# A change to a kernel

A Trainium2 kernel in Tile. Each change is traced through the code before it is run; then its result is given, and at the end why.

## The reference

~~~python
import math
import jax, jax.numpy as jnp
from jax import lax
import numpy as np
D_MODEL = 1024
BATCH = 1
SEQ = 512
DEPTH = 1
MIX_WIDTH = D_MODEL
FNET_WIDTH = MIX_WIDTH // 2
FNET_GROUPS = 4
FNET_GROUP_DIM = FNET_WIDTH // FNET_GROUPS
HEAD_DIM = 64
N_Q_HEADS = (MIX_WIDTH - FNET_WIDTH) // HEAD_DIM
N_KV_HEADS = 2
GQA_GROUP = N_Q_HEADS // N_KV_HEADS
ATTN_WIDTH = N_Q_HEADS * HEAD_DIM
KV_WIDTH = N_KV_HEADS * HEAD_DIM
IN_WIDTH = FNET_WIDTH + ATTN_WIDTH + 2 * KV_WIDTH
D_FF = 2752
GRID_W = 64
AXIS_DIM = HEAD_DIM // 2
ROPE_THETA = 10000.0
Q_BLOCK = 128
EPS = 1e-6
kernel_name = "hybrid_fnet_gqa_axial_macaron_encoder"
def rms_norm(x, g):
    xf = x.astype(jnp.float32)
    y = xf * lax.rsqrt(jnp.mean(xf * xf, axis=-1, keepdims=True) + EPS)
    return (y * g.astype(jnp.float32)).astype(x.dtype)
def swiglu(h, w_gate, w_up, w_down):
    return (jax.nn.silu(h @ w_gate) * (h @ w_up)) @ w_down
def axial_rope_tables(seq):
    rows = seq // GRID_W
    row_idx = jnp.repeat(jnp.arange(rows, dtype=jnp.float32), GRID_W)
    col_idx = jnp.tile(jnp.arange(GRID_W, dtype=jnp.float32), rows)
    inv_freq = ROPE_THETA ** (-jnp.arange(0, AXIS_DIM, 2, dtype=jnp.float32) / AXIS_DIM)
    ang_r = row_idx[:, None] * inv_freq[None, :]
    ang_c = col_idx[:, None] * inv_freq[None, :]
    return jnp.cos(ang_r), jnp.sin(ang_r), jnp.cos(ang_c), jnp.sin(ang_c)
def rotate(x, cos, sin):
    half = x.shape[-1] // 2
    x1, x2 = x[..., :half], x[..., half:]
    c = cos[None, :, None, :].astype(x.dtype)
    s = sin[None, :, None, :].astype(x.dtype)
    return jnp.concatenate([x1 * c - x2 * s, x1 * s + x2 * c], axis=-1)
def apply_axial_rope(x, tables):
    cr, sr, cc, sc = tables
    return jnp.concatenate([rotate(x[..., :AXIS_DIM], cr, sr),
                            rotate(x[..., AXIS_DIM:], cc, sc)], axis=-1)
def fourier_mixer(hf, fnet_w, fnet_b):
    b, s, _ = hf.shape
    g = hf.reshape(b, s, FNET_GROUPS, FNET_GROUP_DIM).astype(jnp.float32)
    mixed = jnp.real(jnp.fft.fft2(g, axes=(1, 3), norm="ortho")).astype(hf.dtype)
    out = jnp.einsum('bsgc,gcd->bsgd', mixed, fnet_w) + fnet_b[None, None]
    return out.reshape(b, s, FNET_WIDTH)
def gqa_attention(q, k, v, q_norm, k_norm):
    b, s, _ = q.shape
    q = rms_norm(q.reshape(b, s, N_Q_HEADS, HEAD_DIM), q_norm)
    k = rms_norm(k.reshape(b, s, N_KV_HEADS, HEAD_DIM), k_norm)
    v = v.reshape(b, s, N_KV_HEADS, HEAD_DIM)
    tables = axial_rope_tables(s)
    q = apply_axial_rope(q, tables)
    k = apply_axial_rope(k, tables)
    scale = 1.0 / math.sqrt(HEAD_DIM)
    n_blocks = s // Q_BLOCK
    qb = q.reshape(b, n_blocks, Q_BLOCK, N_KV_HEADS, GQA_GROUP, HEAD_DIM)
    qb = jnp.moveaxis(qb, 1, 0)
    def attend_block(q_blk):
        scores = jnp.einsum('bqhgd,bkhd->bhgqk', q_blk, k).astype(jnp.float32) * scale
        p = jax.nn.softmax(scores, axis=-1).astype(v.dtype)
        return jnp.einsum('bhgqk,bkhd->bqhgd', p, v)
    o = lax.map(attend_block, qb)
    o = jnp.moveaxis(o, 0, 1)
    return o.reshape(b, s, ATTN_WIDTH)
def setup_inputs(seed: int = 0) -> dict:
    key = jax.random.key(seed)
    ks = jax.random.split(key, 20)
    D, F = D_MODEL, D_FF
    nrm = lambda k, shape, fan_in: jax.random.normal(k, shape, jnp.float32) * fan_in ** -0.5
    gain = lambda k, n: 1.0 + 0.05 * jax.random.normal(k, (n,), jnp.float32)
    return {
        "x": jax.random.normal(ks[0], (BATCH, SEQ, D), jnp.float32),
        "ffn1_norm": gain(ks[1], D),
        "ffn1_w_gate": nrm(ks[2], (D, F), D),
        "ffn1_w_up": nrm(ks[3], (D, F), D),
        "ffn1_w_down": nrm(ks[4], (F, D), F),
        "mix_norm": gain(ks[5], D),
        "w_in": nrm(ks[6], (D, IN_WIDTH), D),
        "fnet_w": nrm(ks[7], (FNET_GROUPS, FNET_GROUP_DIM, FNET_GROUP_DIM), FNET_GROUP_DIM),
        "fnet_b": 0.02 * jax.random.normal(ks[8], (FNET_GROUPS, FNET_GROUP_DIM), jnp.float32),
        "q_norm": gain(ks[9], HEAD_DIM),
        "k_norm": gain(ks[10], HEAD_DIM),
        "w_out": nrm(ks[11], (MIX_WIDTH, D), MIX_WIDTH),
        "ffn2_norm": gain(ks[12], D),
        "ffn2_w_gate": nrm(ks[13], (D, F), D),
        "ffn2_w_up": nrm(ks[14], (D, F), D),
        "ffn2_w_down": nrm(ks[15], (F, D), F),
        "final_norm": gain(ks[16], D),
    }
def reference(x, ffn1_norm, ffn1_w_gate, ffn1_w_up, ffn1_w_down, mix_norm, w_in,
              fnet_w, fnet_b, q_norm, k_norm, w_out, ffn2_norm, ffn2_w_gate,
              ffn2_w_up, ffn2_w_down, final_norm):
    for _ in range(DEPTH):
        x = x + 0.5 * swiglu(rms_norm(x, ffn1_norm), ffn1_w_gate, ffn1_w_up, ffn1_w_down)
        h = rms_norm(x, mix_norm)
        u = h @ w_in
        o0 = FNET_WIDTH
        o1 = o0 + ATTN_WIDTH
        o2 = o1 + KV_WIDTH
        f_out = fourier_mixer(u[..., :o0], fnet_w, fnet_b)
        a_out = gqa_attention(u[..., o0:o1], u[..., o1:o2], u[..., o2:], q_norm, k_norm)
        x = x + jnp.concatenate([f_out, a_out], axis=-1) @ w_out
        x = x + 0.5 * swiglu(rms_norm(x, ffn2_norm), ffn2_w_gate, ffn2_w_up, ffn2_w_down)
    return rms_norm(x, final_norm)
_drawn_inputs = setup_inputs
def setup_inputs(seed=0):
    import zlib
    import numpy as np
    out = dict(_drawn_inputs(seed))
    spreads = {}
    factors = {'fnet_b': 4.642, 'q_norm': 8.0, 'k_norm': 8.0, 'ffn2_norm': 3.19}
    for name, (base, spread) in spreads.items():
        noise = np.random.default_rng([zlib.crc32(name.encode()), seed]).standard_normal(out[name].shape)
        drawn = base * np.exp(spread * noise) if base else spread * noise
        out[name] = __import__('jax').numpy.asarray(drawn.astype(out[name].dtype))
    for name, factor in factors.items():
        out[name] = (out[name] * factor).astype(out[name].dtype)
    return out
~~~

## The kernel

This version passes the check below. Parts that the changes do not touch are left out, as marked.

~~~python
import concourse.bass as bass
import concourse.tile as tile
from concourse import mybir
from concourse._compat import with_exitstack
from concourse.masks import make_identity
F32 = mybir.dt.float32
F32R = mybir.dt.float32r
BF16 = mybir.dt.bfloat16
AF = mybir.ActivationFunctionType
ALU = mybir.AluOpType
AX = mybir.AxisListType
P = 128
S = 512
D = 1024
KD = D // P
F = 2752
NF = F // P
FT = F - NF * P
NC = 2 * NF + 1
HD = 64
EPS = 1e-6
WARM = 9
FURTHER = 36
FURTHER_IN = "f0", "f1", "f2", "f3"
ROOM = 64
FRONT, LOWER, NEAR = 16, -12, 4
ASIDE = 40
NS = 12
GROUPS1 = ((0, "t", 1, 2), range(3, 9), range(9, 15), range(15, 21))
# ... lines 30 to 35 stand in the diff
SKIP = 4
LAST = 3
CUT = 1, P // 2
HI_DVE = ("f0", "f1")
SWAP_DMA = ("q1", "q2", "q3")
ORDERED = {getattr(mybir.EngineType, e) for e in ("PE", "DVE", "Activation", "Pool", "SP")}
ORDER = """
wk.r wq2.r wq0.r wq1.r wk.h wk.l wv.r k.0 k.1 wq0.h k.2 wq0.l k.3 wq1.h k.4 k.5 k.6 k.7 n1.c k.sq q0.0 cos
wq2.h q0.1 k.pq q0.2 q0.3 n1.m k.rc f0.r q0.4 q0.5 k.s0 q0.6 wq2.l k.s1 q0.7 k.sw q0.sq q2.0 wq1.l kw kp wv.h
q0.pq q1.0 k.rs q0.rc q2.1 q1.1 q1.2 q0.s0 q1.3 km q1.4 q0.sw k0.0 wv.l k1.0 q1.5 q1.6 q0.rs q0.ah q0.bh k0.3
q1.7 k0.2 k1.1 q1.sq k1.3 k0.1 q2.2 wq3.r q2.3 q1.sw q0.al q0.s1 k1.2 v.0 q0.bl q2.4 s001 s002 q1.rc s011
wq3.h m001 s010 m011 pos q2.5 s013 v.1 q1.sd q2.6 m010 e011 q2.7 e001 m002 m013 wq3.l s012 e002 s000 e010
e013 v.2 m012 f1.r q2.sq q2.sw v.3 q1.rs f0.h q3.0 v.4 e012 s003 g01 g02 v.5 f3.r m003 q1.ah q1.pq q3.1 v.6
q2.sd m000 q3.2 n002 v.7 q1.bh n001 q1.s0 n012 q1.al e000 e003 q1.s1 q1.bl f1.h s103 n1.p q3.3 g00 q3.4 g03
q2.rc vt n000 q3.5 n003 vp m103 t000 f1.l vs t003 n011 f0.l n010 q3.6 e103 n013 q3.7 t001 h000 h001 t002
q2.rs q3.sw s101 l001 v.h f00.0 l000 f2.r h002 m101 s110 q2.bh s111 l002 v.l f02.0 m111 q2.bl q3.sq f2.h o0.r
f00.1 s100 e101 f00.u m110 m100 e111 t011 g11 q3.sd s112 v000 v001 m112 h003 q2.pq h011 f02.1 l003 l011 v002
s113 s102 q2.ah q2.s0 n101 q2.s1 e100 e110 v003 t010 n111 f02.e h010 m113 t012 q2.al m102 h012 e113 e102
q3.rc o00.c t013 g13 f03.0 e112 l010 f02.h g10 f2.l f03.1 f01.0 fw.r o1.r n103 n100 v010 s213 l012 q3.pq g12
h013 o00.a q3.rs n102 f01.1 m213 f3.h f01.u q3.s0 v011 s203 v012 l013 t100 e213 fw.h m203 n110 t101 h100 h101
t102 f3.l t103 v013 l100 f10.0 o01.c q3.ah f10.1 f03.e s210 l101 h102 o01.a f03.h e203 s202 n112 l102 g23
q3.bh s212 v100 m210 n113 n203 v101 m212 h103 e210 fw.l q3.s1 m202 f12.0 t113 f02.l f12.1 r0.h l103 f10.u
q3.al s201 t110 v102 s200 v103 o4.r e212 h113 r0.l f12.e f03.l t111 t112 n213 e202 m200 f11.0 h110 o10.c l110
o10.a f13.0 m201 o2.r h111 e200 f12.h e201 g20 s211 q3.bl o0.h g22 o3.r l111 n200 m211 s303 f11.1 e211 m303
f13.1 n202 map1 f11.u v110 o1.h o5.r l113 map0 o0.l h112 f13.e f12.l d00 s313 map0.h v111 g21 l112 e303
map0.l n201 m313 map1.h s301 d01 f13.h d0.h t200 n210 d10 m301 f13.l d11 h200 n212 d1.h v112 t201 d0.l v113
map1.l c0.s l200 h201 o6.r d1.l t203 o11.c l201 t202 c0.c c0.q c1.s o11.a h203 e313 e301 h202 s312 v200 l203
c0.o c1.c m312 v201 n211 l202 s310 s311 c1.q e312 t210 g33 c0.h t213 h210 o2.h d20 d21 d2.h v202 t211 c1.o
v203 m310 e310 l210 t212 h211 c1.h d30 m311 h212 o2.l s300 n303 d2.l l211 e311 v210 l212 d31 c2.c c0.l h213
v211 m300 l213 d3.h n313 s302 m302 g31 c2.s v212 e300 c1.l v213 y0.0 y2.0 e302 g30 c2.q o21.c d3.l g32 n311
y2.1 n310 n312 c3.s o1.l c2.o c2.h n302 n300 y0.1 y1.0 c3.c o21.a t311 c3.q o7.r o20.c n301 y1.1 t310 c2.l
y0.2 y2.2 h310 y1.2 c3.o t300 c3.h o20.a t302 t301 l310 h300 c3.l l300 h302 v310 y0.3 r1.h l302 h301 h311
l301 v300 y2.3 t312 l311 v301 t303 v311 h303 t313 h312 r1.l l303 l312 v302 h313 y0.4 v303 y0.5 v312 l313 v313
r2.h y1.3 o30.c y1.4 o31.c y2.4 o30.a o31.a r2.l y1.5 y0.6 r3.h r3.l y0.7 y2.5 o5.h y0.x y0.q y1.6 y1.7 y2.6
o5.l y2.7 y1.x y2.x y5.0 o3.h y5.1 o3.l o6.h y5.2 y2.q o6.l y5.3 y5.4 y3.0 y1.h y3.1 y5.5 y3.2 y2.h y1.l y3.3
y1.q y6.0 y5.6 y5.7 y6.1 y3.4 o4.h o4.l y5.x y3.5 y6.2 y3.6 y3.7 y1.a y0.h y4.0 y0.l y3.x y4.1 y6.3 y3.h y5.h
y4.2 y4.3 y2.l y6.4 o7.h y4.4 o7.l y6.5 y4.5 y4.6 y2.a y4.7 y6.6 y7.0 y3.q y6.7 y7.1 y7.2 y3.a y5.q y7.3 y4.x
y4.q y7.4 y3.l y4.a y5.a y5.l y6.x y7.5 y6.q y6.a y7.6 y6.h y7.7 y6.l y4.h y7.x y4.l y7.q y7.a y7.h y7.l
"""
def asf(ap):
    return ap.bitcast(F32)
@with_exitstack
def encoder(ctx, tc, A, out):
    nc = tc.nc
    cp = ctx.enter_context(tc.tile_pool(name="const", bufs=1))
    wp = ctx.enter_context(tc.tile_pool(name="weights", bufs=3))
    whole = cp.tile([P, FRONT + NS * KD * P + 2 * ROOM], F32R, name="ring")
    ring = whole[:, FRONT:]
    taken = []
    def room(pool, n):
        pool.tile([P, n // 4], F32, name=f"room{len(rooms)}")
        rooms.append(n)
    rooms = []
    room(cp, 192)
    tp = ctx.enter_context(tc.tile_pool(name="temps", bufs=2))
    pp = ctx.enter_context(tc.tile_pool(name="psum", bufs=8, space=bass.MemoryType.PSUM))
    def bank(name):
        return pp.tile([P, S], F32, tag="bank", name=name)
    gx = cp.tile([P, 4 * KD + KD * S], F32, name="gx")
    gains = gx[:, : 4 * KD].rearrange("p (n k) -> p n k", k=KD)
    xt = gx[:, 4 * KD :].rearrange("p (k s) -> p k s", s=S)
    x = [xt[:, k, :] for k in range(KD)]
    hh, hl = (
        [whole[:, k * KD * P + o * S + NEAR : k * KD * P + (o + 1) * S + NEAR] for k in range(KD)] for o in range(2)
    )
    def in_order():
        return tc.manual_schedule(engines={mybir.EngineType.PE, mybir.EngineType.SP})
    def run(steps):
        for _, f, a in steps:
# ... lines 105 to 115 left out
    def slot():
        i = next(i for i, t in enumerate(plain) if all(t is not q for q in taken))
        plain.append(plain.pop(i))
        return plain[-1]
    def weight_slots(n=KD, skip=0):
        c = slice(skip, skip + n * P)
# ... lines 122 to 126 left out
    def rest_by_dma(lo, hi, src):
        nc.scalar.activation(lo, asf(hi), AF.Copy, scale=-1.0)
        nc.gpsimd.dma_start(out=lo, in_=src, accum_op=ALU.add)
    def parts_of(n):
        return (slice(0, CUT[1]), slice(CUT[1], HALF)) if n == CUT[0] else (slice(0, HALF),)
    def weights(src, name, n=KD, raw=None, by_dma=False, skip=0):
# ... lines 133 to 136 left out
        else:
            nc.scalar.copy(hi[:, :n, :], raw[:, :n, :])
# ... lines 139 to 143 left out
    def turned(ap):
        return ap.rearrange("p (a b c) -> p b a c", b=4, c=4)
    def product(ps, whi, wlo, mhi, mlo, first, last, cut=False, turn=False):
        if turn:
            ps, mhi, mlo = turned(ps), turned(mhi), turned(mlo)
            for a, b in ((whi, mhi), (whi, mlo), (wlo, mhi)):
                nc.tensor.matmul(ps, a, b, start=first and b is mhi and a is whi, stop=last and a is wlo)
            return
        nc.tensor.matmul(ps, whi, mhi, start=first, stop=False)
        for t in parts_of(CUT[0]) if cut else (slice(0, ps.shape[-1]),):
            nc.tensor.matmul(ps[:, t], whi, mlo[:, t], start=False, stop=False)
        nc.tensor.matmul(ps, wlo, mhi, start=False, stop=last)
    class Norm:
# ... lines 157 to 164 left out
            self.scale_low(k)
        def scale_high(self, k, by=None):
            g = gains[:, self.n, k : k + 1]
            if by:
                by.tensor_scalar(out=hh[k], in0=x[k], scalar1=g, scalar2=None, op0=ALU.mult)
            else:
                nc.scalar.activation(hh[k], x[k], AF.Copy, scale=g)
        def scale_low(self, k):
            g = gains[:, self.n, k : k + 1]
            nc.vector.scalar_tensor_tensor(
                out=hl[k], in0=x[k], scalar=g, in1=asf(hh[k]), op0=ALU.mult, op1=ALU.subtract
            )
        def square(self, k, t=slice(0, S)):
            sq = self.acc if k == 0 else tp.tile([P, S], F32, tag="sq", name=f"sq{self.n}_{k}_{t.start}")
            nc.scalar.activation(sq[:, t], x[k][:, t], AF.Square)
            return sq
        def sums(self, k):
            sq = self.square(k)
            if k:
                nc.vector.tensor_tensor(out=self.acc, in0=self.acc, in1=sq, op=ALU.add)
        def add(self, k):
            self.scale(k)
            self.sums(k)
        def column(self, parts, c0=0, c1=4):
            ps = bank(f"ss{self.n}_{c0}")
            for c in range(c0, c1):
                self.sum(ps, c, parts)
            self.mean(ps, c0, c1)
            self.power(c0, c1)
        def sum(self, ps, c, parts, first=True, last=True, **how):
            for i, p in enumerate(parts):
                nc.tensor.matmul(
                    ps[:, 2 * c : 2 * c + 2], p[:, c * P : (c + 1) * P], ones,
                    start=first and i == 0, stop=last and i == len(parts) - 1, **how,
                )
        def mean(self, ps, c0, c1):
            cs = slice(c0, c1)
            nc.vector.tensor_scalar(
                out=self.ms[:, cs], in0=ps[:, 0:8].rearrange("p (c t) -> p c t", t=2)[:, cs, 0],
                scalar1=1.0 / D, scalar2=EPS, op0=ALU.mult, op1=ALU.add,
            )
        def power(self, c0, c1):
            cs = slice(c0, c1)
            nc.gpsimd.tensor_tensor(out=self.r[:, cs], in0=self.ms[:, cs], in1=mhalf[:, cs], op=ALU.pow)
        def turn(self, ps, c):
            r = self.r[:, c : c + 1].to_broadcast([P, P])
            nc.tensor.transpose(ps[:, c * P : (c + 1) * P], r, ident)
        def row(self, c0=0, c1=4):
            ps = bank(f"rp{self.n}_{c0}")
            for c in range(c0, c1):
                self.turn(ps, c)
            t = slice(c0 * P, c1 * P)
            nc.scalar.copy(self.rb[:, t], ps[:, t])
            return ps
        def rows(self, c0, c1):
            pss = [bank(f"rp{self.n}_{c0}{i}") for i in range(2)]
            for ps in pss:
                for c in range(c0, c1):
                    self.turn(ps, c)
            t = slice(c0 * P, c1 * P)
            nc.scalar.copy(self.rb[:, t], pss[1][:, t])
            return pss[0]
    def ffn(norm, after, wgu, wd, wdt, groups, opening, closing):
        n_ = norm.n
        n_plain = len(groups[0])
        with tc.tile_pool(name=f"act{n_}", bufs=1) as ap, tc.tile_pool(name=f"sums{n_}", bufs=2) as sp:
# ... lines 231 to 237 stand in the diff
                where[j] = free.pop(0)
                return where[j]
            own, shared = slots[:KD], slots[KD:]
            tw = [
                ring[:, 3 * i * KD * P + ASIDE : 3 * i * KD * P + ASIDE + PLACES * LAST * P]
                .rearrange("p (m c) -> p m c", c=LAST * P) for i in range(2)
            ]
            def gate(c, between={}, by_dma=False):
                whi, wlo = weights(wgu[c], f"gu{n_}_{c}", by_dma=by_dma)
                ps = bank(f"gu{n_}_{c}")
                for k in range(KD):
                    between.get(k, int)()
                    product(ps, whi[:, k, :], wlo[:, k, :], hh[k], hl[k], k == 0, k == KD - 1, turn=True)
                return ps
            def tail_weights():
                raw = wp.tile([P, D], F32, tag="raw", name=f"rawt{n_}")
                nc.sync.dma_start(out=raw[0:FT], in_=wdt)
                nc.sync.dma_start(out=raw[FT:P], in_=wdt)
                thi = slot()
                plain.insert(0, plain.pop())
                nc.scalar.copy(thi, raw)
                for i in range(2):
                    c = slice(i * S, (i + 1) * S)
                    wt.append(tp.tile([P, S], F32R, tag="sq", name=f"wt{n_}_{i}"))
                    nc.scalar.copy(wt[i][0:FT], asf(thi[0:FT, c]))
                    lows(wt[i][FT:P], raw[FT:P, c], thi[FT:P, c])
            part = {n: rt[:, i] for i, n in enumerate(("b11", "b22", "b21", "t1", "t2", "t3", "t4"))}
            def operands(rp, i0, i1):
                for i in range(i0, i1):
                    b = sp.tile([P, 4, HALF], F32, tag="raw_g", name=f"b{n_}_{i}")
                    for o, k in ((0, i), (2, i + KH)):
                        nc.vector.scalar_tensor_tensor(
                            out=b[:, o : o + 2].rearrange("p a b -> p (a b)"), in0=x[k],
                            scalar=gains[:, norm.n, k : k + 1], in1=rp, op0=ALU.mult, op1=ALU.mult,
                        )
                    b12, b11, b22, b21 = (b[:, o] for o in range(4))
                    t = sp.tile([P, 4, HALF], F32, tag=("s12", "s34")[i % 2], bufs=1, name=f"t{n_}_{i}")
# ... lines 275 to 281 stand in the diff
                        else:
                            rest_by_dma(l, h, src)
            def back(ts):
                plain[:] = [t for t in plain if all(t is not q for q in ts)]
            def take():
                taken.append((own or shared).pop(0))
                return taken[-1]
            def give(*ts):
                for t in ts:
                    taken[:] = [q for q in taken if q is not t]
                    (shared if any(t is q for q in slots[KD:]) else own).append(t)
            def prepare(j):
                g = sp.tile([P, KD * P], F32, tag="raw_g", name=f"raw_g{n_}_{j}")
                u = wp.tile([P, KD * P], F32, tag="raw", name=f"raw_u{n_}_{j}")
                for t, c in ((g, 2 * j), (u, 2 * j + 1)):
                    nc.sync.dma_start(out=t.rearrange("p (a b) -> p a b", b=P), in_=wgu[c])
                a11, a12, a21, a22 = g[:, :S], g[:, S:], u[:, :S], u[:, S:]
                s12 = sp.tile([P, 2 * S], F32, tag="s12", bufs=1, name=f"s12_{n_}_{j}")
                s34 = sp.tile([P, 2 * S], F32, tag="s34", bufs=1, name=f"s34_{n_}_{j}")
                w = {}
                def both(names, src):
                    hi, lo = (take() for _ in range(2))
                    nc.scalar.copy(hi, src)
                    lows(lo, src, hi)
                    for i, n in enumerate(names):
                        w[n] = tuple(t[:, i * S : (i + 1) * S] for t in (hi, lo))
                    w[max(names, key=USES.index), "slots"] = hi, lo
                def single(n, src):
                    t = take()
                    hi, lo = t[:, :S], t[:, S:]
                    nc.scalar.copy(hi, src)
                    lows(lo, src, hi)
                    w[n] = hi, lo
                    w[n, "slots"] = (t,)
                def combine(out, a, b, op):
                    nc.vector.tensor_tensor(out=out, in0=a, in1=b, op=op)
                return w, [
                    (both, ("a11", "a12"), g),
                    (combine, s12[:, :S], a21, a22, ALU.add),
                    (combine, s12[:, S:], s12[:, :S], a11, ALU.subtract),
                    (both, ("s1", "s2"), s12),
                    (single, "a22", a22),
                    (combine, s34[:, :S], a11, a21, ALU.subtract),
                    (combine, s34[:, S:], a12, s12[:, S:], ALU.subtract),
                    (both, ("s3", "s4"), s34),
                ]
# ... lines 328 to 383 stand in the diff
                        del banks[j]
                for s in range(7 * len(js)):
                    i, n = divmod(s, 7)
                    if n == 2 and i:
                        step(js[i - 1], done[i - 1][0], 9)
                    if n == 0 and i + 1 < len(js):
                        done.append(prepare(js[i + 1]))
                        ahead = list(done[-1][1])
                    if n != 2:
                        step(js[i], done[i][0], n)
                    if i + 1 < len(js):
                        for _ in range(PIECES[n]):
                            f, *a = ahead.pop(0)
                            f(*a)
                return lambda: step(js[-1], done[-1][0], 9)
            def down(d, group, gi):
                js = [j for j in group if j != "t"]
                src, halves_ = wd[d][:, js[0] : js[-1] + 1, :], closing and gi == len(groups) - 1 and d >= KD - LAST
                raw = raws[d] = raw_tile(src, f"dn{n_}_{d}_{gi}", len(js))
                whi, wlo = weights(src, "", len(js), raw, skip=SKIP if halves_ else 0)
                if halves_:
                    token_weights(d, js)
                w = wt[d // 4][:, d % 4 * P : (d % 4 + 1) * P]
                def steps(ps, t):
                    for i, j in enumerate(group):
                        h, l = (at[:, where[j], o, t] for o in range(2))
                        first, last = i == 0, i == len(group) - 1
                        turn = t == every
                        if j == "t":
                            o, h, l = (turned(p) if turn else p for p in (ps[:, t], h, l))
                            nc.tensor.matmul(o, w, h, start=first, stop=False)
                            nc.tensor.matmul(o, w, l, start=False, stop=last)
                        else:
                            k = j - js[0]
                            cut = first and d == KD - LAST and t == slice(0, HALF)
                            product(ps[:, t], whi[:, k, :], wlo[:, k, :], h, l, first, last, cut, turn)
                        yield
                return steps
            def token_weights(d, group):
                c = slice((d - KD + LAST) * P, (d - KD + LAST + 1) * P)
                hi, lo = (t[:, : len(group), c] for t in tw)
                raw = raws[d][:, : len(group)]
                nc.scalar.activation(hi, raw, AF.Copy, scale=0.5)
                nc.vector.scalar_tensor_tensor(
                    out=lo, in0=raw, scalar=0.5, in1=asf(hi), op0=ALU.mult, op1=ALU.subtract
                )
            def by_tokens(ps, c, group):
                t = slice(c * P, (c + 1) * P)
                for i in range(LAST):
                    nc.tensor.matmul(
                        ps[:, i * P : (i + 1) * P], x[KD - LAST + i][:, t], ident, is_transpose=True,
                        start=i == 0, stop=False, skip_group_check=True,
                    )
                for j in group:
                    h, l = (at[:, where[j], o, t] for o in range(2))
                    whi, wlo = (w[:, j - group[0]] for w in tw)
                    for a, b in ((h, whi), (l, whi), (h, wlo)):
                        nc.tensor.matmul(
                            turned(ps[:, : LAST * P]), a, turned(b), start=False, stop=j == group[-1] and b is wlo,
                            skip_group_check=True,
                        )
                    yield
            def finished(c):
                return sp.tile([P, D], F32, tag="raw_g", name=f"y{c}")
            def residual(d, ps, t):
                nc.vector.scalar_tensor_tensor(
                    out=x[d][:, t], in0=ps[:, t], scalar=0.5, in1=x[d][:, t], op0=ALU.mult, op1=ALU.add
                )
            every = slice(0, S)
            for gi, group in enumerate(groups):
# ... lines 454 to 457 left out
                else:
# ... lines 459 to 461 left out
                    pss = dict(enumerate(opening(gate, lambda: norm.column([norm.acc]), lambda: row.append(norm.row()))))
                    back(lent[:2])
                    due, parts, left = [*pss, "t"], list(range(KH)), range(2 * len(pss), 2 * n_plain)
                    pss["t"] = [gate(2 * NF)]
                    tail_weights()
                    for i, c in enumerate(left):
                        pss.setdefault(c // 2, []).append(gate(c, by_dma=i in (1,) if n_ else i > 0))
                        if due:
                            j = due.pop(0)
                            evacuate(at[:, place(j)], n_, pss[j], norm)
                        if c % 2 and c != left[-1]:
                            due.append(c // 2)
                        while len(parts) * len(left) > (len(left) - 1 - i) * KH:
                            o = parts.pop(0)
                            operands(row[0], o, o + 1)
                    def rest():
                        evacuate(at[:, place(n_plain - 1)], n_, pss[n_plain - 1], norm)
                def added(d, ps):
                    residual(d, ps, every)
                    if last:
                        (after.sums if closing else after.add)(d)
                    if ahead:
                        f, *a = ahead.pop(0)
                        f(*a)
                waiting, downs = [], []
                for d in range(KD):
# ... lines 488 to 495 left out
                    ps = bank(f"dn{n_}_{d}_{gi}")
                    while len(downs) < min(d + 1 + (0 if gi or not n_ else 2), KD):
                        downs.append(down(len(downs), group, gi))
                    steps = downs[d](ps, every)
                    for _ in range(len(group) - (last and d < 2)):
                        next(steps)
# ... lines 502 to 511 left out
                    for d_, ps, steps in waiting:
                        for _ in steps:
                            pass
                        added(d_, ps)
# ... lines 516 to 521 left out
    def evacuate(at, n_, pss, norm):
        g = tp.tile([P, S], F32, tag="g", name=f"g{n_}p")
        u = tp.tile([P, S], F32, tag="u", name=f"u{n_}p")
        h, l = at[:, 0], at[:, 1]
        if len(pss) == 2:
# ... lines 527 to 530 left out
            nc.scalar.copy(h, u)
            lows(l, u, h)
        else:
            o, p = slice(FT, P), slice(0, FT)
# ... lines 535 to 537 left out
            nc.scalar.copy(h[o], u[o])
            nc.scalar.copy(h[p], u[o])
            lows(l[o], u[o], h[o])
            nc.scalar.copy(l[p], asf(l[o]))
    raws = [wp.tile([P, 2, 4, P], F32, tag="raw", name=f"raw_first{i}") for i in range(KH)]
# ... lines 543 to 545 left out
    busy = bank("busy")
    for _ in range(WARM):
# ... lines 548 to 559 left out
    for i in range(1, KH):
        load_x(i + 1)
        nc.sync.dma_start(out=raws[i], in_=A["first"][i - 1])
# ... lines 563 to 572 left out
    def opening1(gate, column, row):
        pss = [bank(f"gu0_{c}") for c in range(4)]
        ws = []
        def highs(i, k):
            n0.scale_high(k, None if k else nc.vector)
            hi, _ = ws[i]
            for c in (slice(0, 2), slice(2, 4)) if k == 0 else (slice(0, 4),):
                nc.scalar.copy(hi[:, k % 2, c], raws[i][:, k % 2, c])
# ... lines 581 to 583 left out
        def products(k):
            hi, lo = ws[k // 2]
            passes = [(c, w, m) for w, m in ((hi, hh), (hi, hl), (lo, hh)) for c in range(4)]
            for n, (c, w, m) in enumerate(passes):
# ... lines 588 to 591 left out
                nc.tensor.matmul(
                    turned(pss[c]), w[:, k % 2, c], turned(m[k]), start=k == 0 and m is hh and w is hi,
# ... lines 594 to 596 left out
        def sums():
            ss.append(bank("ss0"))
            for c in range(4):
                n0.sum(ss[0], c, [n0.acc])
        with tc.manual_schedule(engines={mybir.EngineType.Activation, mybir.EngineType.DVE}):
# ... lines 602 to 616 left out
            weight_lows(KH - 1, KD - 1)
# ... lines 618 to 624 left out
    with tc.tile_pool(name="mix", bufs=1) as mp, tc.tile_pool(name="mixt", bufs=1) as mt:
        room(mp, 96)
        kst = [[mp.tile([P, S], F32R, name=f"ks{v}{o}") for o in range(2)] for v in range(2)]
# ... lines 628 to 630 left out
        part = [near[:, NEAR + i * S : NEAR + (i + 1) * S] for i in range(16)]
        eh, el = ([[part[4 * n + 2 * h + i].rearrange("p (a b) -> p a b", a=2) for i in range(2)] for h in range(2)] for n in range(2))
# ... lines 633 to 652 left out
        spare, held = [bank(f"mix{i}") for i in range(8)], {}
# ... lines 654 to 661 left out
        def weight_ops(name, src, n=KD):
# ... lines 663 to 666 left out
            def _():
                ws[name] = hi, lo = tuple(weight_slots())
                if name in FURTHER_IN:
                    i = next(i for i, t in enumerate([slots[KD], slots[KD + 2], more[0]]) if t is plain[-2])
                    assert plain[-1] is [slots[KD + 1], slots[KD + 3], more[1]][i]
                    ws[name] = hi, lo = further(*((ring, KD, 0), (ring, KD + 2, 1), (more_tile, 0))[i])
                (nc.vector.tensor_copy if name in HI_DVE else nc.scalar.copy)(hi[:, :n, :], raws[name][:, :n, :])
# ... lines 674 to 678 left out
        def project_ops(c, name):
            weight_ops(f"w{name}", A["wins"][c])
            def step(k):
                if k == 0:
                    banks[name] = bank_for(name, {"v": 1, "k": 3, "q0": 3}.get(name, 2))
                whi, wlo = ws[f"w{name}"]
                product(banks[name], whi[:, k, :], wlo[:, k, :], hh[k], hl[k], k == 0, k == KD - 1, turn=True)
            for k in range(KD):
                op(f"{name}.{k}")(lambda k=k: step(k))
        def rope_ops(name, g):
# ... lines 689 to 721 left out
            def _():
                r, sw = rots[name], swaps[name]
                nc.vector.tensor_tensor(out=sw, in0=sw, in1=sin, op=ALU.mult)
                nc.vector.tensor_tensor(out=r, in0=r, in1=sw, op=ALU.add)
        def heads_ops(name, t):
# ... lines 727 to 734 left out
            def _():
                pq = banks[f"pq{name}"].rearrange("p (c t e) -> p c t e", c=4, t=2)
                nc.vector.tensor_reduce(out=v, in_=pq, axis=AX.X, op=ALU.add)
                read(f"pq{name}")
                nc.vector.tensor_tensor(out=v, in0=v, in1=er, op=ALU.add)
# ... lines 740 to 743 left out
        def query_ops(t):
# ... lines 745 to 747 left out
            def _():
                qa[t] = part[8 + t]
                nc.scalar.copy(qa[t][0:HD], rots[name][0:HD])
# ... lines 751 to 754 left out
            def _():
                qb[t] = part[12 + t]
                nc.scalar.copy(qb[t][HD:P], rots[name][HD:P])
# ... lines 758 to 760 left out
        kw = tp.tile([P, 4, 2, HD], F32, tag="wide", bufs=1, name="kw")
        def key_ops():
# ... lines 763 to 777 left out
            for v in range(2):
                own = slice(v * HD, (v + 1) * HD)
                oth = slice((1 - v) * HD, (2 - v) * HD)
                h1, h2 = kst[v]
                op(f"k{v}.0")(lambda own=own, h1=h1: nc.scalar.copy(h1[own], rots["k"][own]))
                op(f"k{v}.1")(lambda own=own, oth=oth, h1=h1: lows(h1[oth], rots["k"][own], h1[own]))
                op(f"k{v}.2")(lambda own=own, oth=oth, h2=h2: nc.scalar.copy(h2[oth], rots["k"][own]))
                op(f"k{v}.3")(lambda own=own, h1=h1, h2=h2: lows(h2[own], rots["k"][own], h1[own]))
        @op("vt")
        def _():
            rots["v"] = tp.tile([P, S], F32, tag="g", name="vt")
            nc.scalar.copy(rots["v"], banks["v"])
# ... lines 790 to 805 left out
        op("v.h")(lambda: nc.scalar.copy(vst[:, :, :, 0, :], values()))
# ... lines 807 to 813 left out
        def fproject_ops(h, c):
            cs = slice(c * P, (c + 1) * P)
            def half(i):
# ... lines 817 to 819 left out
                whi, wlo = fweights(2 * h + i)
                for a in range(4):
                    k = 4 * i + a
                    nc.tensor.matmul(ps, hh[k][:, cs], whi[:, a, :], start=k == 0, stop=False)
                    nc.tensor.matmul(ps, hl[k][:, cs], whi[:, a, :], start=False, stop=False)
                    nc.tensor.matmul(ps, hh[k][:, cs], wlo[:, a, :], start=False, stop=k == KD - 1)
# ... lines 826 to 836 left out
            def _():
                fes[h, c] = e = tp.tile([P, 2, 256], F32, tag="g", name=f"fe{h}{c}")
                for o, how in ((0, ALU.add), (1, ALU.subtract)):
# ... lines 840 to 843 left out
            op(f"f{h}{c}.h")(lambda: nc.scalar.copy(eh[h][c - 2], fes[h, c]))
# ... lines 845 to 847 left out
        def fold_ops(t):
            @op(f"map{t}")
            def _():
                banks[f"map{t}"] = bank_for(f"map{t}")
                whi, wlo = (w[:, :4, :].rearrange("p a b -> p (a b)") for w in ws["fw"])
                product(banks[f"map{t}"], chan[:, 2 * t, :], chan[:, 2 * t + 1, :], whi, wlo, True, True)
            op(f"map{t}.h")(lambda: nc.scalar.copy(mapw[t][0], banks[f"map{t}"]))
# ... lines 855 to 858 left out
        def position_ops(g):
            gs = slice(g % 2 * P, (g % 2 + 1) * P)
            dh, dl = hh[2 + g % 2], hl[2 + g % 2]
            name = f"d{g}"
            def add(w, m, t, order=lambda ps: ps):
                ps, first = banks[name], not started
                started.append(t)
                nc.tensor.matmul(
                    order(ps[:, t]), w, m, start=first, stop=len(started) == 12, skip_group_check=True
                )
            started = []
            def sums(o):
                if not started:
                    banks[name] = bank_for(name, 1)
                for i in range(2):
                    h, l = (e[g // 2][i][:, o, gs] for e in (eh, el))
                    t, m = (slice(256, 512), sins) if o else (slice(0, 258), coss)
                    if o and i == 0:
                        add(h, turned(both), slice(0, S), turned)
                        add(l, turned(both), slice(0, S), turned)
                    else:
                        add(h, m[0][i], t)
                        add(l, m[0][i], t)
                    add(h, m[1][i], t)
            op(f"{name}0")(lambda: sums(0))
            op(f"{name}1")(lambda: sums(1))
            op(f"{name}.h")(lambda: nc.scalar.copy(dh, banks[name]))
# ... lines 886 to 890 left out
        def channel_ops(g):
            gs = slice(g * P, (g + 1) * P)
# ... lines 893 to 902 left out
            def _():
                fos[g, 0] = mt.tile([P, 256], F32, tag="fq", name=f"fq{g}")
                nc.scalar.copy(fos[g, 0], banks[f"ps{g}"][:, 0:256])
                read(f"ps{g}")
            @op(f"c{g}.o")
            def _():
# ... lines 909 to 911 left out
                nc.vector.tensor_scalar(
                    out=o[:, 0:257:256], in0=pc[:, 0:257:256], scalar1=b, scalar2=None, op0=ALU.add
                )
                for out, how in ((o[:, 1:256], ALU.add), (o[:, 257:512], ALU.subtract)):
                    nc.vector.scalar_tensor_tensor(out=out, in0=pc[:, 1:256], scalar=b, in1=q[:, 1:256], op0=ALU.add, op1=how)
                read(f"pc{g}")
            op(f"c{g}.h")(lambda: nc.scalar.copy(mh[g], fos[g, 1]))
            op(f"c{g}.l")(lambda: lows(ml[g], fos[g, 1], mh[g]))
        prob, parts, pts, outs, pair, zs, zps, sps, mxs = {}, {}, {}, {}, {}, {}, {}, {}, {}
        def score_ops(t, b, c):
# ... lines 922 to 924 left out
            def _():
                q = (qa, qb)[b][t][:, c * P : (c + 1) * P]
                sps[n] = bank_for(f"s{n}")
                nc.tensor.matmul(turned(sps[n]), q, turned(kst[b][0]), start=True, stop=False)
                nc.tensor.matmul(turned(sps[n]), q, turned(kst[b][1]), start=False, stop=True)
# ... lines 930 to 943 left out
        def turn_ops(t, b, kc):
# ... lines 945 to 951 left out
            def _():
                ph = mt.tile([P, S], F32R, tag="ph", bufs=3, name=f"ph{n}")
                nc.scalar.copy(ph, pts[n])
# ... lines 955 to 968 left out
        def attended_ops(t, b, kc):
            n = f"{t}{b}{kc}"
            @op(f"v{n}")
            def _():
# ... lines 973 to 975 left out
                for i, p in enumerate(parts[n]):
                    nc.tensor.matmul(turned(outs[t, b]), w, turned(p), start=kc == 0 and i == 0, stop=kc == 3 and i == 1)
            if kc < 3:
                return
            own = slice(b * HD, (b + 1) * HD)
            @op(f"o{t}{b}.c")
            def _():
                if t not in pair:
                    pair[t] = tp.tile([P, S], F32, tag="u", name=f"oo{t}")
                nc.scalar.copy(pair[t][own], outs[t, b][HD:P])
            @op(f"o{t}{b}.a")
            def _():
                o = pair[t][own]
                nc.vector.tensor_tensor(out=o, in0=outs[t, b][0:HD], in1=o, op=ALU.add)
                read(f"o{t}{b}")
        def result_ops(t):
            op(f"r{t}.h")(lambda: nc.scalar.copy(qa[t], pair[t]))
            op(f"r{t}.l")(lambda: lows(qb[t], pair[t], qa[t]))
        def output_ops(d):
            weight_ops(f"o{d}", A["wo"][d])
            name = f"y{d}"
            def step(k):
                if k == 0:
                    banks[name] = bank_for(name)
                whi, wlo = ws[f"o{d}"]
                m = (mh[k], ml[k]) if k < 4 else (qa[k - 4], qb[k - 4])
                product(banks[name], whi[:, k, :], wlo[:, k, :], *m, k == 0, k == KD - 1, turn=True)
# ... lines 1003 to 1005 left out
            def _():
                nc.vector.tensor_tensor(out=x[d], in0=banks[name], in1=x[d], op=ALU.add)
# ... lines 1008 to 1013 left out
            if d:
                op(f"{name}.a")(lambda: nc.vector.tensor_tensor(out=n2.acc, in0=n2.acc, in1=sqs[name], op=ALU.add))
        for c, n in enumerate(("k", "q0", "q1", "q2", "q3", "v")):
# ... lines 1017 to 1047 left out
        def _():
            nc.vector.tensor_reduce(out=n1.ms, in_=banks["ss"].rearrange("p (c e) -> p c e", c=4), axis=AX.X, op=ALU.add)
            read("ss")
            nc.vector.tensor_scalar(out=n1.ms, in0=n1.ms, scalar1=1.0 / D, scalar2=EPS, op0=ALU.mult, op1=ALU.add)
# ... lines 1052 to 1064 left out
    first, rest = out[0].rearrange("p (k s) -> p k s", s=HALF), out[1].rearrange("p (c n) -> p c n", n=D)
    def finish_half():
        t = slice(0, HALF)
        pr = n3.row(0, 2)
        for ks in (0, 1), (4, 5), (2, 3), (6, 7):
            if ks[0] in by_pool:
                for k in ks:
                    nc.gpsimd.tensor_tensor(out=x[k][:, t], in0=x[k][:, t], in1=n3.rb[:, t], op=ALU.mult)
                    nc.scalar.dma_start(out=first[:, k], in_=x[k][:, t])
            else:
                block = slice(ks[0], ks[-1] + 1)
                y = xt[:, block, t]
                nc.vector.tensor_tensor(out=y, in0=y, in1=pr[:, t].unsqueeze(1).to_broadcast(list(y.shape)), op=ALU.mult)
                nc.sync.dma_start(out=first[:, block], in_=y)
    def gained(k, t=slice(0, S)):
        nc.scalar.activation(x[k][:, t], x[k][:, t], AF.Copy, scale=gains[:, 3, k : k + 1])
    def closing(downs, residual, by_tokens, finished):
        n, fewer = LAST * P, KD - LAST
        gt = tp.tile([P, S], F32, tag="wide", bufs=1, name="gt")[:, :n]
# ... lines 1084 to 1086 left out
        t0 = slice(0, HALF)
        for d, steps in downs:
            ps = bank(f"last{d}0")
            for _ in steps(ps, t0):
                pass
            residual(d, ps, t0)
            sq = n3.square(d, t0)
            nc.vector.tensor_tensor(out=n3.acc[:, t0], in0=n3.acc[:, t0], in1=sq[:, t0], op=ALU.add)
            gained(d, t0)
        turned = []
        squares = tp.tile([P, 4, 2], F32, tag="z", bufs=2, name="squares")[:, :, 0]
        def inverse(c, ps, z=None):
            sq = tp.tile([P, S], F32, tag="sq", name=f"sqt{c}")
            cs = slice(c, c + 1)
            nc.scalar.activation(sq[:, :n], ps[:, :n], AF.Square, scale=D**-0.5, accum_out=squares[:, cs])
            if c == 3:
                sums = bank("ss3_3")
                n3.sum(sums, c, [n3.acc])
                n3.mean(sums, c, c + 1)
                for a, b in (0, 3), (3, fewer):
                    pt = bank(f"xt{a}")
                    for k in range(a, b):
                        nc.tensor.transpose(pt[:, (k - a) * P : (k - a + 1) * P], x[k][:, c * P :], ident)
                    turned.append((a, pt[:, : (b - a) * P]))
            nc.vector.tensor_tensor(out=squares[:, cs], in0=squares[:, cs], in1=n3.ms[:, cs], op=ALU.add)
# ... lines 1112 to 1114 left out
        def finish(c, ps):
            t = slice(c * P, (c + 1) * P)
            pr = bank(f"rp3_{c}")
# ... lines 1118 to 1126 left out
        def finish_last(z):
# ... lines 1128 to 1130 left out
            for a, ps in turned:
                c = slice(n + a * P, n + a * P + ps.shape[-1])
# ... lines 1133 to 1136 left out
        for c in (2, 3):
            ps = bank(f"last{c}")
            for i, _ in enumerate(by_tokens(ps, c)):
                if (c, i) == (2, 2):
                    n3.column([n3.acc], 0, 2)
                    sums = bank("ss3_2")
# ... lines 1143 to 1189 left out
def _layout(i):
    import numpy as np
    def first(w):
        return w[:4].reshape(4, P, KH, 2, P).transpose(2, 1, 3, 0, 4)
# ... lines 1194 to 1214 left out
    return {
# ... lines 1216 to 1219 left out
        "first": first(wgu1)[1:],
        "first0": first(wgu1)[0].transpose(1, 0, 2, 3),
# ... lines 1222 to 1232 left out
def kernel(**inputs):
# ... lines 1234 to 1243 left out
    out = nc.dram_tensor("out_y", (2, P, KD * HALF), F32, kind="ExternalOutput").ap()
# ... lines 1245 to 1249 left out
    halves = [y[0].reshape(P, KD, HALF).transpose(2, 1, 0).reshape(HALF, D)]
# ... lines 1251 to 1255 left out
~~~

## The check

Each version is built for the chip and then run in the instruction-level simulator with its race detector on. The run must end, and the outputs must be finite and agree with the reference within bounds. A version can fail by a data race, a semaphore race, a deadlock, NaN or inf, wrong values, a read of memory that it has not written, or a refusal by the build. The simulator fills memory that was never written with NaN and refuses most reads of bytes that still belong to an earlier tile. Tile gives a tile its slot at its first write; tiles of one tag take their slots in the order in which the code first writes them, while other ready work may be reordered; a deadlock over slots is found when the kernel is built.

## Change 1, to the kernel above

~~~diff
--- before.py
+++ after.py
@@ -30,6 +30,8 @@
 GROUPS2 = ((0, "t", 1), range(2, 8), range(8, 14), range(14, 21))
 PLACES = 7
 HALF = S // 2
+WIDE = ('a12', 'a22')
+FULL = "a12",
 USES = "a11", "a12", "s1", "s2", "s4", "s3", "a22"
 PIECES = (0, 2, 2, 0, 2, 1, 1)
 KH = KD // 2
@@ -231,7 +233,7 @@
             room(ap, 128)
             acts = ap.tile([P, PLACES * 2 * S + ROOM], F32R, name=f"at{n_}")
             at = acts[:, FRONT + LOWER : FRONT + LOWER + PLACES * 2 * S].rearrange("p (n a b) -> p n a b", a=2, b=S)
-            rt = ap.tile([P, 7, 2, KH, HALF], F32R, name=f"rt{n_}")
+            rt = ap.tile([P, 7, KH, 2, HALF], F32R, name=f"rt{n_}")
             wt, raws = [], {}
             free, where = list(range(PLACES)), {}
             def place(j):
@@ -275,7 +277,7 @@
                     for o, (p, q) in enumerate(((b12, b11), (b22, t[:, 0]), (b22, b12), (b21, t[:, 1]))):
                         nc.vector.tensor_tensor(out=t[:, o], in0=p, in1=q, op=ALU.subtract)
                     for src, c in ((b[:, 1:], slice(0, 3)), (t, slice(3, 7))):
-                        h, l = rt[:, c, 0, i], rt[:, c, 1, i]
+                        h, l = rt[:, c, i, 0], rt[:, c, i, 1]
                         nc.scalar.copy(h, src)
                         if src is t or i < (1 if n_ else 2):
                             lows(l, src, h)
@@ -328,56 +330,71 @@
             def seven(js, done):
                 done = [done]
                 banks = {}
-                count = iter(range(84 * len(js)))
                 def multiply(ps, wn, on, w, first):
-                    (whi, wlo), (mhi, mlo) = w[wn], (part[on][:, i] for i in range(2))
+                    (whi, wlo), t0 = w[wn], slice(0, HALF)
                     for i in range(KH):
-                        ks = slice(i * P, (i + 1) * P)
-                        for o, (a, b) in enumerate(((whi, mhi), (whi, mlo), (wlo, mhi))):
-                            for t in parts_of(next(count)):
+                        ks, m = slice(i * P, (i + 1) * P), part[on][:, i].rearrange("p a b -> p (a b)")
+                        start, stop = first and i == 0, i == KH - 1
+                        if wn in WIDE and (i or wn in FULL):
+                            nc.tensor.matmul(turned(ps), whi[:, ks], turned(m), start=start, stop=False, skip_group_check=True)
+                        else:
+                            for o in range(2):
+                                t = slice(o * HALF, (o + 1) * HALF)
                                 nc.tensor.matmul(
-                                    ps[:, t], a[:, ks], b[:, i, t], start=first and i == 0 and o == 0,
-                                    stop=i == KH - 1 and o == 2, skip_group_check=not first,
+                                    ps[:, t if wn in WIDE else t0], whi[:, ks], m[:, t],
+                                    start=start and o == 0 or wn in WIDE and o == 1, stop=False, skip_group_check=True,
                                 )
+                        nc.tensor.matmul(
+                            ps[:, :HALF], wlo[:, ks], m[:, :HALF], start=False, stop=stop, skip_group_check=True
+                        )
                     give(*w.get((wn, "slots"), ()))
-                def kept(ps, n, j):
-                    t = sp.tile([P, HALF], F32, tag=n, name=f"{n}{n_}_{j}")
-                    nc.scalar.copy(t, ps)
-                    return t
+                def added(out, ps, other, n):
+                    nc.vector.tensor_tensor(out=out, in0=ps[:, :HALF], in1=other, op=ALU.add)
+                    if n in WIDE:
+                        nc.vector.tensor_tensor(out=out, in0=ps[:, HALF:], in1=out, op=ALU.add)
+                def kept(out, ps, wide=False):
+                    nc.scalar.copy(out, ps[:, HALF:] if wide else ps[:, :HALF])
+                    if wide:
+                        nc.vector.tensor_tensor(out=out, in0=ps[:, :HALF], in1=out, op=ALU.add)
+                def part_tile(n, j):
+                    return sp.tile([P, HALF], F32, tag=n, name=f"{n}{n_}_{j}")
                 def step(j, w, n):
                     b = banks.setdefault(j, {})
                     if n == 0:
-                        b["r"] = bank(f"r{n_}_{j}")[:, :HALF]
+                        b["r"], b["p1"] = bank(f"r{n_}_{j}"), part_tile("p1", j)
                         multiply(b["r"], "a11", "b11", w, True)
-                        b["p1"] = kept(b["r"], "p1", j)
+                        kept(b["p1"], b["r"])
                     elif n == 1:
-                        ps = bank(f"p2{n_}_{j}")[:, :HALF]
+                        ps = bank(f"p2{n_}_{j}")
                         multiply(ps, "a12", "b21", w, True)
                         b["g"] = tp.tile([P, S], F32, tag="g", name=f"g{n_}_{j}")
-                        nc.vector.tensor_tensor(out=b["g"][:, HALF:], in0=ps, in1=b["p1"], op=ALU.add)
+                        added(b["g"][:, HALF:], ps, b["p1"], "a12")
                     elif n == 3:
-                        b["q"] = bank(f"q{n_}_{j}")[:, :HALF]
+                        b["q"], b["p5"] = bank(f"q{n_}_{j}"), part_tile("p5", j)
                         multiply(b["q"], "s1", "t1", w, True)
-                        b["p5"] = kept(b["q"], "p5", j)
+                        kept(b["p5"], b["q"])
                     elif n == 4:
                         multiply(b["r"], "s2", "t2", w, False)
-                        b["u2"] = kept(b["r"], "u2", j)
+                        b["u2"] = part_tile("u2", j)
+                        kept(b["u2"], b["r"])
                     elif n == 5:
                         multiply(b["q"], "s4", "b22", w, False)
-                        nc.vector.tensor_tensor(out=b["g"][:, :HALF], in0=b["q"], in1=b["u2"], op=ALU.add)
+                        added(b["g"][:, :HALF], b["q"], b["u2"], "s4")
                         nc.scalar.activation(b["g"], b["g"], AF.Silu)
                     elif n == 6:
                         multiply(b["r"], "s3", "t3", w, False)
                         b["u"] = tp.tile([P, S], F32, tag="u", name=f"u{n_}_{j}")
-                        nc.scalar.copy(b["u"][:, :HALF], b["r"])
-                        nc.vector.tensor_tensor(
-                            out=b["u"][:, :HALF], in0=b["u"][:, :HALF], in1=b["p5"], op=ALU.add
-                        )
+                        u = b["u"][:, :HALF]
+                        if "s3" in WIDE:
+                            added(u, b["r"], b["p5"], "s3")
+                        else:
+                            nc.scalar.copy(u, b["r"][:, :HALF])
+                            nc.vector.tensor_tensor(out=u, in0=u, in1=b["p5"], op=ALU.add)
                     elif n == 9:
                         multiply(b["r"], "a22", "t4", w, False)
                         u, i = b["u"], place(j)
                         h, l = at[:, i, 0], at[:, i, 1]
-                        nc.scalar.copy(u[:, HALF:], b["r"])
+                        kept(u[:, HALF:], b["r"], "a22" in WIDE)
                         nc.vector.tensor_tensor(out=u, in0=b["g"], in1=u, op=ALU.mult)
                         nc.scalar.copy(h, u)
                         lows(l, u, h)
~~~

### Trace

1. The hunks in diff order.
   - Constants: adds `WIDE = ('a12', 'a22')` and `FULL = "a12",`, a one-element tuple.
   - `rt` changes from `[P, 7, 2, KH, HALF]` to `[P, 7, KH, 2, HALF]`. The size is the same; the high/low index moves inside the k index.
   - `operands`: `h, l` become `rt[:, c, i, 0]` and `rt[:, c, i, 1]`.
   - `multiply`: new matmul forms on `ps`, which is now a full 512-column bank. `count` and its `parts_of` split are gone.
   - `kept` is rewritten and `added` is new; tags `p1`, `p5`, `u2` now come from `part_tile`.
   - `step`: banks `r`, `p2`, `q` are passed whole, and the reads use `added` or `kept`, except the direct `nc.scalar.copy` at n = 6.

2. `rt` layout. `part[n] = rt[:, i]` is now `[P, 4, 2, 256]`. In `multiply`, `part[on][:, i]` is `[P, 2, 256]`, and merging `a b` gives 512 adjacent columns: 0:256 high, 256:512 low. The writers fill `rt[:, 0:3, i, 0]` of shape `[P, 3, 256]` from `b[:, 1:]`, which is `[P, 3, 256]`, and `rt[:, 3:7, i, 0]` from `t`, `[P, 4, 256]`. `lows` or `rest_by_dma` fills index 1. The operand order b11, b22, b21, t1..t4 is unchanged. Every byte read has a writer under the right index, so the layout closes.

3. Operand legality. `turned` needs a column count divisible by 16: 512 = 32·4·4, and output and moving operand get the same permutation. The output is one 2 KiB bank, `whi[:, ks]` is `[P, 128]`, and no matmul exceeds 512 columns. In `added`, both vector instructions take one input from `ps` and one from SBUF. `kept` with `wide` copies `ps[:, HALF:]` on ScalarE and then adds `ps[:, :HALF]` on VectorE, again one PSUM input. The Trainium skill's PSUM page limits a VectorE instruction to one PSUM tensor input, and that holds. The inner `added(out, ps, other, n)` is local to `seven`; the later `added(d, ps)` belongs to the `ffn` body. No collision of names.

4. Slots. For `p1` and `p5`, `part_tile` is called before `multiply`, but the slot is taken at the first write, which is the copy after the products. The first-write order p1, p5, u2 per j is as before, and each tag is `[P, HALF]` as before. The PSUM tile was already a whole bank sliced to half, so the bank count does not change. No new wait cycle appears.

5. Narrow products, `a11` on `r` (n = 0, `first` True).
   - i = 0, o = 0: `ps[:, t0]`, `whi·mhi`, `start` True. o = 1: `wn in WIDE` is False and `start and o == 0` is False, so `whi·mlo` adds into the same columns. Then `wlo·mhi` adds with `start=False`.
   - i = 1..3: all `start=False`; the last `wlo` has `stop` True.
   Result: columns 0:256 hold a11·b11. The opening `start` clears the written-bits of the whole bank, so columns 256:512 are clear. `s2` and `s3` have `first` False, are not wide, and add to columns 0:256. `s1` and `s4` act likewise on `q`. These close.

6. `a12` on bank `p2` (n = 1, `first` True, in `FULL`).
   - i = 0: one matmul over 512 columns with `start` True; columns 0:256 get `whi·mhi`, 256:512 get `whi·mlo`. `wlo·mhi` then adds to 0:256, whose bits are set.
   - i = 1, 2, 3: 512-column matmuls with `start=False`, all bits set, all add.
   The read sums the two halves plus `p1`: `added(b["g"][:, HALF:], ps, b["p1"], "a12")`. Neither half is missed, and no second `start` occurs. The columns 256:512 get no final `stop`; the PSUM page says that flag has no observable effect, and `skip_group_check=True` is given. This closes.

7. `a22` on bank `r` (n = 9, `first` False, in `WIDE` but not in `FULL`). On entry columns 0:256 hold a11·b11 + s2·t2 + s3·t3, bits set; columns 256:512 have clear bits.
   - i = 0: `if wn in WIDE and (i or wn in FULL)` is False, so the two-pass branch runs.
   - o = 0: `ps[:, 0:256]`, `start=start and o == 0 or wn in WIDE and o == 1`. `start` is `first and i == 0`, False, so the flag is False. `whi·mhi` adds to the running sum.
   - o = 1: `ps[:, 256:512]`, and the same expression gives `wn in WIDE and o == 1`, True. This matmul carries a start flag.
   Question: does that start flag touch columns 0:256? The PSUM page states that on trn2 it clears the bits of the whole 2 KiB bank over the written quadrants, whichever bytes the matmul writes; data stay. With M = 128 all four quadrants are covered. So the bits of 0:256 become clear while the sum still sits there.
   - Next, `nc.tensor.matmul(ps[:, :HALF], wlo[:, ks], m[:, :HALF], start=False, ...)`: the bits are clear, so `wlo·mhi` overwrites. The running sum and the i = 0 `whi·mhi` are gone.
   - i = 1: the 512-column matmul with `start=False` adds onto 0:256 (now only the low product) and onto 256:512.
   - i = 3 ends likewise.
   TensorE matmuls complete in program order, so every schedule that keeps this code order meets the loss.

8. Could the written-bits instead be cleared only over the columns the start matmul names? The passing code tests this. In `position_ops`, `first = not started` gives `start` only to the first product, over `slice(0, 258)`; `add(h, turned(both), slice(0, S), turned)` then writes all 512 columns with `start=False`. Columns 258:512 are correct there only if the first start also cleared them, in a bank reused after other matmuls. `by_tokens` leans on the same thing with `start=i == 0` over three column slices. So the whole-bank reading is the one this kernel depends on.

9. What is lost. For each ordinary j in both FFNs, `kept(u[:, HALF:], b["r"], "a22" in WIDE)` returns the a22·t4 remainder without its first `whi·mhi` and without a11·b11 + s2·t2 + s3·t3. The values are finite, since the overwritten columns hold written products. They are multiplied by `b["g"]` into `at`, go through `down` and land in `x`. The dropped terms are of full magnitude for half the tokens, far beyond rounding.

10. Remaining places. Reads of `r` at n = 0, 4, 6 come before the `a22` products by the tile's own dependencies; n = 9 of j runs after n = 6 of j, as before. Columns 256:512 of `r` are first read at n = 9, after o = 1 has written them, so no unwritten read occurs. With `count` removed only the split of one early matmul vanishes; `parts_of` still serves `product`. The `give` of weight slots stays after the products. Nothing here fails earlier.

11. Forecast. No build refusal, unwritten read, race or cycle follows from the printed lines. The start flag on the second half of `a22`'s first k clears the bits of the shared bank `r`, and the next low product overwrites the accumulated sum, on every schedule and for every ordinary j. The run should end with finite but wrong outputs.

Verdict before the run: it gives wrong values (chance of passing: 5 in 100).

### Result

The version gave wrong values.

~~~text
output 0 (1, 512, 1024): relative error 9.079e-01 (under 2e-2 is asked for); farthest at (0, 424, 1007): -2.7981762886047363 for 2.772745370864868
~~~

## Trying a fix

Step 7 found it: `wn in WIDE and o == 1` gives `a22` a second start flag in bank `r`. The 9.079e-01 error, farthest at token 424 of output 0, fits the lost sum in `u[:, HALF:]`. The repair must leave `a11`'s start as that bank's only one.

~~~diff
--- before.py
+++ after.py
@@ -343,5 +343,5 @@
                                 nc.tensor.matmul(
                                     ps[:, t if wn in WIDE else t0], whi[:, ks], m[:, t],
-                                    start=start and o == 0 or wn in WIDE and o == 1, stop=False, skip_group_check=True,
+                                    start=start and o == 0, stop=False, skip_group_check=True,
                                 )
                         nc.tensor.matmul(
~~~

The start flag of `a11` already clears the written-bits of the whole bank. Columns 256:512 stay clear until `a22`, whose first `whi·mlo` then overwrites there, while `whi·mhi` and `wlo·mhi` add to the kept sum in 0:256. The later 512-column products add in both halves. Instructions, tiles and reads stay the same in number. The risk left is a second fault hidden by the large error. Chance of passing: 93 in 100.

The patched version passed the check.

The run confirms that dropping the o == 1 term is enough for the check; the patched version was not run on a chip. The patch cures the fault: `a22` now only adds to the kept sum, and its first `whi·mlo` overwrites clear columns. It gives up nothing of the change: `WIDE`, `FULL`, the new `rt` layout and the wide products stay. The printed code shows no second place to mend.

## Why change 1 failed

The deciding rule comes from the Trainium skill's PSUM page: a start flag belongs to the whole 2 KiB bank in the quadrants written, not to the columns named. It clears written-bits and leaves data, so the next product without the flag replaces the data.

Before the change, start needed `first`, which is False for every product that continues a sum in `r` or `q`.

A chip would be harmed: the page reports such clearing on silicon as wrong numbers without an error.

The trace in hindsight. The forecast was right. Step 7 decided it, evaluating the start expression for `a22` at i = 0 with `first` False and applying the whole-bank clear; step 8 supported that rule from `position_ops`. Step 9's "for each ordinary j in both FFNs" and step 11's "for every ordinary j" are too wide: the first `n_plain` j of each FFN go through `evacuate` and never through `multiply`, so only the j passed to `seven` are hit, and those calls are not printed. Step 10's "the split of one early matmul" is too narrow: `count` was made anew in each call of `seven`, so one split vanishes per call, which changes no value. The patched version differs in that one start term alone, so the two runs settle step 8's question for the simulator: the clear is not confined to the columns the start matmul names.

To carry over. When a change places a second partial sum in the unused half of a PSUM bank, evaluate the start flag of every matmul for the groups that continue an earlier sum: a start in either half clears the written-bits of the whole bank in the quadrants it writes.
